# A change to a kernel

A Trainium2 kernel in Tile. Each change is traced through the code before it is run; then its result is given, and at the end why.

## The inputs

From the reference program:

~~~python
D_MODEL = 1024
BATCH = 1
SEQ = 512
DEPTH = 2
CHUNK = 64
N_MIXERS = 2
N_SB_LAYERS = (DEPTH + 1) // 2
N_TM_LAYERS = DEPTH // 2
SB_HEADS = 16
SB_HEAD_DIM = D_MODEL // SB_HEADS
SB_QBLOCK = 128
TM_CHUNK = 128
TM_GROUPS = 8
TM_GROUP_DIM = D_MODEL // TM_GROUPS
D_FF = -(-8 * D_MODEL // (3 * 256)) * 256
EPS = 1e-6
kernel_name = "hybrid_stickbreak_tokenmlp_swiglu"
_drawn_inputs = setup_inputs
def setup_inputs(seed: int = 0) -> dict:
    key = jax.random.key(seed)
    ks = jax.random.split(key, 24)
    D = D_MODEL
    def nrm(k, shape, s):
        return jax.random.normal(k, shape, jnp.float32) * s
    return {
        "x": nrm(ks[0], (BATCH, SEQ, D), 1.0),
        "c": nrm(ks[1], (BATCH, D), 1.0),
        "mix_ada_w": nrm(ks[2], (DEPTH, D, 3 * D), 0.5 * D ** -0.5),
        "mix_ada_b": nrm(ks[3], (DEPTH, 3 * D), 0.02),
        "mix_pre_g": 1.0 + nrm(ks[4], (DEPTH, D), 0.02),
        "mix_post_g": 1.0 + nrm(ks[5], (DEPTH, D), 0.02),
        "sb_w_qkv": nrm(ks[6], (N_SB_LAYERS, D, 3 * D), D ** -0.5),
        "sb_w_o": nrm(ks[7], (N_SB_LAYERS, D, D), D ** -0.5),
        "tm_w_in": nrm(ks[8], (N_TM_LAYERS, D, 2 * D), D ** -0.5),
        "tm_ln_g": 1.0 + nrm(ks[9], (N_TM_LAYERS, D), 0.02),
        "tm_w_s": nrm(ks[10], (N_TM_LAYERS, TM_GROUPS, TM_CHUNK, TM_CHUNK), TM_CHUNK ** -0.5),
        "tm_b_s": 1.0 + nrm(ks[11], (N_TM_LAYERS, TM_GROUPS, TM_CHUNK), 0.02),
        "tm_w_out": nrm(ks[12], (N_TM_LAYERS, D, D), D ** -0.5),
        "ffn_ada_w": nrm(ks[13], (DEPTH, D, 3 * D), 0.5 * D ** -0.5),
        "ffn_ada_b": nrm(ks[14], (DEPTH, 3 * D), 0.02),
        "ffn_pre_g": 1.0 + nrm(ks[15], (DEPTH, D), 0.02),
        "ffn_post_g": 1.0 + nrm(ks[16], (DEPTH, D), 0.02),
        "ffn_w_gate": nrm(ks[17], (DEPTH, D, D_FF), D ** -0.5),
        "ffn_w_up": nrm(ks[18], (DEPTH, D, D_FF), D ** -0.5),
        "ffn_w_down": nrm(ks[19], (DEPTH, D_FF, D), D_FF ** -0.5),
    }
def setup_inputs(seed=0):
    import zlib
    import numpy as np
    out = dict(_drawn_inputs(seed))
    spreads = {}
    factors = {'mix_pre_g': 5.84,
     'mix_post_g': 6.536,
     'tm_ln_g': 59.49,
     'tm_b_s': 52.241,
     'ffn_pre_g': 5.039,
     'ffn_post_g': 22.288}
    for name, (base, spread) in spreads.items():
        noise = np.random.default_rng([zlib.crc32(name.encode()), seed]).standard_normal(out[name].shape)
        drawn = base * np.exp(spread * noise) if base else spread * noise
        out[name] = __import__('jax').numpy.asarray(drawn.astype(out[name].dtype))
    for name, factor in factors.items():
        out[name] = (out[name] * factor).astype(out[name].dtype)
    return out
~~~

## The kernel

This version passes the check below.

~~~python
from contextlib import ExitStack
import numpy as np
import concourse.bass as bass
import concourse.tile as tile
from concourse import mybir
from concourse._compat import with_exitstack
F32 = mybir.dt.float32
F32R = mybir.dt.float32r
AF = mybir.ActivationFunctionType
ALU = mybir.AluOpType
P = 128
T = 512
NT = T // P
D = 1024
KD = D // P
DFF = 2816
KF = DFF // P
NPAIR = 8
EPS = 1e-6
@with_exitstack
def trunk(ctx: ExitStack, tc: tile.TileContext, A: dict, out: bass.AP):
    nc = tc.nc
    consts = ctx.enter_context(tc.tile_pool(name="consts", bufs=1))
    wraw = ctx.enter_context(tc.tile_pool(name="wraw", bufs=2))
    wpool = ctx.enter_context(tc.tile_pool(name="wpool", bufs=5))
    adas = ctx.enter_context(tc.tile_pool(name="adas", bufs=1))
    npool = ctx.enter_context(tc.tile_pool(name="npool", bufs=2))
    small = ctx.enter_context(tc.tile_pool(name="small", bufs=4))
    s4 = ctx.enter_context(tc.tile_pool(name="s4", bufs=28))
    dram = ctx.enter_context(tc.tile_pool(name="dram", bufs=1, space=bass.MemoryType.DRAM))
    psum = ctx.enter_context(tc.tile_pool(name="psum", bufs=1, space=bass.MemoryType.PSUM))
    uid = [0]
    last_sqrt = [None]
    last_act = [None]
    def nm(s):
        uid[0] += 1
        return f"{s}_{uid[0]}"
    def slot(dt, name, a=2, b=512):
        return s4.tile([P, a, b], dt, tag="s4", name=nm(name))
    def bank(name, tag="b"):
        return psum.tile([P, 512], F32, tag=tag, bufs=6 if tag == "b" else 2, name=nm(name))
    act = nc.scalar
    pe = {"prev": None, "chain": False}
    class Written:
        def __init__(self, engine):
            self.engine, self.prev, self.chain = engine, None, False
        def __getattr__(self, name):
            f = getattr(self.engine, name)
            def call(*a, **k):
                b = f(*a, **k)
                if self.chain and self.prev is not None:
                    order(b, self.prev)
                self.prev = b
                return b
            return call
    dve = Written(nc.vector)
    def pe_op(b):
        if pe["chain"] and pe["prev"] is not None:
            order(b, pe["prev"])
        pe["prev"] = b
    def order(b, before):
        tc.add_manual_dep(
            b.ins, before.ins.name,
            mybir.DependencyInfo(mybir.DependencyClass.NoSync, mybir.DependencyReason.DATA),
            reason="order",
        )
    def mm(o, l, r, start, stop, after=None):
        b = nc.tensor.matmul(o, l, r, start=start, stop=stop, skip_group_check=True)
        pe_op(b)
        if after is not None:
            order(b, after)
    last_tp = [None]
    def transpose(o, i):
        last_tp[0] = nc.tensor.transpose(o, i, ident)
        pe_op(last_tp[0])
    def mm3(o, lh, ll, rh, rl, start, stop):
        mm(o, lh, rh, start, False)
        mm(o, lh, rl, False, False)
        mm(o, ll, rh, False, stop)
    def load(dst, src):
        nc.sync.dma_start(out=dst, in_=src)
    def split(hi, lo, src, hi_dve=False):
        if hi_dve:
            dve.tensor_copy(hi, src)
        else:
            act.activation(hi, src, AF.Copy)
        dve.tensor_tensor(lo, src, hi.bitcast(F32), ALU.subtract)
    stream = []
    got = []
    turn = [-1]
    wpools = [(wpool, 5)]
    fwork = {}
    raws = []
    def wload():
        src, a, b, key = stream[len(raws)]
        if src is None:
            raws.append(block_loads(key[1]))
            return
        raw = wraw.tile([P, a, b], F32, tag="raw", name=nm("raw"))
        load(raw[:], src)
        raws.append(raw)
    def wemit():
        n = len(got)
        src, a, b, key = stream[n]
        if len(raws) == n:
            wload()
        if src is None:
            if len(raws) == n + 1 < len(stream) and stream[n + 1][0] is None:
                wload()
            got.append(blocks(*raws[n]))
            return
        raw = raws[n]
        if dve.chain and len(raws) == n + 1 and stream[n + 1][0] is not None:
            wload()
        h, l = wtile(a, b)
        split(h[:], l[:], raw[:])
        got.append((h, l))
    def wtile(a, b):
        turn[0] = (turn[0] + 1) % sum(c for _, c in wpools)
        pool = wpools[0][0] if turn[0] < wpools[0][1] else wpools[1][0]
        return (
            pool.tile([P, a, b], F32R, tag="wh", name=nm("wh")),
            pool.tile([P, a, b], F32R, tag="wl", name=nm("wl")),
        )
    def block_loads(idx):
        x = wraw.tile([P, KD, P], F32, tag="raw", name=nm("rawx"))
        y = fwork["raw"].tile([P, KD, P], F32, tag="raw2", name=nm("rawy"))
        load(x[:], A["wx"][idx])
        load(y[:], A["wy"][idx])
        return x, y
    def blocks(xr, yr):
        fp = fwork["pool"]
        x = wtile(KD, P)
        split(x[0][:], x[1][:], xr[:])
        b21 = [fp.tile([P, 4, P], F32R, tag=f"b21{i}", name=nm("b21")) for i in range(2)]
        split(b21[0][:], b21[1][:], yr[:, 0:4, :])
        f13 = fp.tile([P, KD, P], F32, tag="f13", name=nm("f13"))
        dve.tensor_tensor(
            f13[:].rearrange("p (a k) f -> p a (k f)", a=2),
            xr[:].rearrange("p (a k) f -> p a (k f)", a=2),
            yr[:, 4:8, :].rearrange("p (a k) f -> p a (k f)", a=1).to_broadcast([P, 2, 512]),
            ALU.add,
        )
        t13 = wtile(KD, P)
        split(t13[0][:], t13[1][:], f13[:])
        f24 = fp.tile([P, KD, P], F32, tag="f24", bufs=1, name=nm("f24"))
        dve.tensor_tensor(f24[:, 0:4, :], f13[:, 0:4, :], xr[:, 4:8, :], ALU.add)
        dve.tensor_tensor(f24[:, 4:8, :], f24[:, 0:4, :], yr[:, 0:4, :], ALU.add)
        t24 = wtile(KD, P)
        split(t24[0][:], t24[1][:], f24[:])
        def half(t, i):
            return lambda k: (t[0][:, 4 * i + k, :], t[1][:, 4 * i + k, :])
        return {
            "B11": half(x, 0), "B22": half(x, 1), "B21": half(b21, 0),
            "T1": half(t13, 0), "T3": half(t13, 1), "T2": half(t24, 0), "T4": half(t24, 1),
        }
    taken = [0]
    def wget(src, look=3):
        n = taken[0]
        taken[0] += 1
        while len(got) < min(n + 1 + look, len(stream)):
            wemit()
        assert stream[n][3] == src, (stream[n][3], src)
        return got[n]
    def wadd(key, a, b, *idx):
        ap = A[key]
        stream.append((ap[idx], a, b, (key,) + idx))
    NH = 3
    NU = 5
    wadd("wv", 2, 512, 0, 0)
    wadd("wqk", 8, P, 0, 0)
    wadd("wqk", 8, P, 0, 1)
    for j in range(1, 4):
        wadd("wv", 2, 512, 0, j)
    for j in range(4):
        wadd("wv", 2, 512, 1, j)
    for i in range(1, NPAIR):
        wadd("wqk", 8, P, i, 0)
        wadd("wqk", 8, P, i, 1)
    for k in range(KD):
        wadd("wo", 1, D, k)
    for l in range(2):
        for f in range(NH):
            wadd("wgu", 8, P, l, f, 0)
            wadd("wgu", 8, P, l, f, 1)
        for f in range(NH, KF):
            stream.append((None, 0, 0, ("blocks", (l, f - NH))))
        for f in range(KF):
            wadd("wdown", 1, D, l, f)
        if l == 0:
            for m in range(NU):
                wadd("win_u", 8, P, m)
            for hf in range(2):
                for j in range(4):
                    wadd("win_v", 2, 512, hf, j)
            for m in range(NU, KD):
                wadd("win_u", 8, P, m)
            for k in range(KD):
                wadd("wout", 1, D, k)
    st0 = tc.tile_pool(name="st0", bufs=1)
    stp = st0.__enter__()
    def ada0_raw(b, q):
        nk, n = (4, 256) if b < 2 else (2, 512)
        raw = stp.tile([P, nk, n], F32, tag="ra", bufs=8, name=nm("ada0"))
        load(raw[:], A["ada0s"][b, q] if b < 2 else A["ada0p"][b - 2, q])
        return raw
    cT = consts.tile([P, KD], F32, name="cT")
    load(cT[:], A["c"])
    x0, a0 = [], []
    for tt in range(NT):
        xt = slot(F32, "x0", 1, 1024)
        load(xt[:, 0, :], A["x"][tt * P : (tt + 1) * P, :])
        x0.append(xt[:, 0, :])
        if tt == 0:
            identt = consts.tile([P, P], F32, name="identt")
            load(identt[:], A["consts"][:, 0, :])
            cols = consts.tile([P, 4, KD], F32, name="cols")
            load(cols[:], A["cols"])
        elif tt == 3:
            a0.extend(ada0_raw(0, q) for q in range(2))
    wload()
    a1 = [ada0_raw(1, q) for q in range(2)]
    wload()
    ident = identt[:]
    ones_r = consts.tile([P, P], F32R, name="ones")[:]
    epsb = consts.tile([P, 1], F32, name="epsb")
    dve.memset(epsb[:], EPS)
    oneb = consts.tile([P, 1], F32, name="oneb")
    dve.memset(oneb[:], 1.0)
    sc = consts.tile([P, KD], F32, name="sc")
    last_act[0] = act.activation(sc[:], cT[:], AF.Silu)
    with tc.issue_after(last_act[0].ins):
        nc.scalar.preload_act_table_set("sqrt_and_others")
    lng = cols[:, 3, :]
    def ada_stt(acc, w, kk):
        dve.scalar_tensor_tensor(
            acc, w, sc[:, kk : kk + 1], acc, ALU.mult, ALU.add
        )
    ada = {}
    class Bg:
        def __init__(self, *parts, slots=False):
            self.slots = slots
            self.bank = lambda: bank("adaps", "p")
            self.parts = [
                (n, int(s), int(s) + (n != "G"), {"G": 2, "A": 1, "B": 0}[n]) for n, s in parts
            ]
            self.gen = self.run()
            self.todo = [(s, part, k) for _, _, s, part in self.parts for k in range(KD)]
            self.raws = []
        def ahead(self, n):
            while len(self.raws) < n:
                raw = fwork["raw"].tile([P, D], F32, tag="raw2", name=nm("rawada"))[:]
                load(raw, A["ada"][self.todo.pop(0)])
                self.raws.append(raw)
        def run(self):
            for name, at, s, part in self.parts:
                acc = slot(F32, name, 1, D)[:, 0, :]
                ada[name, at] = acc
                nc.gpsimd.memset(acc, 0.0)
                load(acc[0:1, :], A["adab"][s, part])
                for k in range(KD):
                    if self.slots:
                        raw = slot(F32, "rawada", 1, D)[:, 0, :]
                        load(raw, A["ada"][s, part, k])
                        yield
                    else:
                        self.ahead(1 + (k + 1 < KD or name != self.parts[-1][0]))
                        raw = self.raws.pop(0)
                    ada_stt(acc, raw, k)
                    if not self.slots:
                        yield
            for name, at, s, part in self.parts:
                acc = ada[name, at]
                if part:
                    row = A["pre_g"] if part == 1 else A["post_g"]
                    g = slot(F32, "g", 1, D)[:, 0, :]
                    load(g, row[s : s + 1, :].to_broadcast([P, D]))
                for b in range(2):
                    c = slice(b * 512, (b + 1) * 512)
                    h = adas.tile([P, 512], F32R, tag="acch", name=nm("acch"))
                    l = adas.tile([P, 512], F32R, tag="accl", name=nm("accl"))
                    split(h[:], l[:], acc[:, c])
                    yield
                    yield
                    ps = self.bank()
                    mm(ps[:], ones_r, h[:], True, False, last_tp[0])
                    mm(ps[:], ones_r, l[:], False, True)
                    if part == 0:
                        act.activation(acc[:, c], ps[:], AF.Copy)
                    elif part == 1:
                        dve.scalar_tensor_tensor(acc[:, c], ps[:], 1.0, g[:, c], ALU.add, ALU.mult)
                    else:
                        dve.tensor_tensor(acc[:, c], ps[:], g[:, c], ALU.mult)
        def step(self, n=1):
            while n and next(self.gen, self) is not self:
                n -= 1
            return n
    def rms(part, first=None):
        bias = epsb
        if first is not None:
            bias = small.tile([P, 1], F32, tag="ss", name=nm("ss"))
            dve.tensor_scalar(bias[:], first, 1.0 / D, EPS, ALU.mult, ALU.add)
        sd = small.tile([P, 1], F32, tag="sd", name=nm("sd"))
        last_sqrt[0] = act.activation(sd[:], part, AF.Sqrt, bias=bias[:], scale=1.0 / D)
        r = small.tile([P, 1], F32, tag="r", name=nm("r"))
        return sd, r
    def new_hT():
        return [
            (slot(F32R, "hTh"), slot(F32R, "hTl")) for _ in range(KD // 2)
        ]
    def hTk(hT, k, lo, n):
        h, l = hT[k // 2]
        return h[:, k % 2, lo : lo + n], l[:, k % 2, lo : lo + n]
    def hB(hT, k, lo, n):
        h, l = hT[lo // 256, k // 4]
        lo %= 256
        return h[:, k % 4, lo : lo + n], l[:, k % 4, lo : lo + n]
    def boundary(s, tt, y, xin, hT, S, tag):
        halves = [slice(0, 512), slice(512, D)]
        sq = [small.tile([P, 1], F32, tag=f"sq{hf}", name=nm("sq")) for hf in range(2)]
        t = npool.tile([P, D], F32, tag="n", name=nm("t"))
        for hf, c in enumerate(halves):
            act.activation(junk[:, c], y[hf][:], AF.Square, accum_out=sq[hf][:])
            if hf == 1:
                sd, r2 = rms(sq[1][:], sq[0][:])
            dve.tensor_tensor(t[:, c], y[hf][:], ada["G", s][:, c], ALU.mult)
        dve.reciprocal(r2[:], sd[:])
        x = xin(tt)
        if s == 3:
            for c in halves:
                dve.scalar_tensor_tensor(x[:, c], t[:, c], r2[:, 0:1], x[:, c], ALU.mult, ALU.add)
                load(out[tt * P : (tt + 1) * P, c], x[:, c])
            return
        dve.scalar_tensor_tensor(x[:], t[:], r2[:, 0:1], x[:], ALU.mult, ALU.add)
        xd[tt] = dram.tile([P, D], F32, tag=f"x{tt}", bufs=2, name=nm("xd"))
        nc.gpsimd.dma_start(out=xd[tt][:], in_=x)
        sx = small.tile([P, 1], F32, tag="sx", name=nm("sx"))
        act.activation(junk[:], x[:], AF.Square, accum_out=sx[:])
        sd, r1 = rms(sx[:])
        dve.tensor_tensor(t[:], x[:], ada["A", s], ALU.mult)
        dve.reciprocal(r1[:], sd[:])
        dve.scalar_tensor_tensor(t[:], t[:], r1[:, 0:1], ada["B", s], ALU.mult, ALU.add)
        late = []
        for q in range(2):
            ps = bank("tp", tag)
            for k in range(4):
                kk = q * 4 + k
                transpose(ps[:, k * P : (k + 1) * P], t[:, kk * P : (kk + 1) * P])
            a = ps[:].rearrange("p (a b) -> p a b", a=4)
            if tt % 2 == 0:
                hT[tt // 2, q] = (slot(F32R, "hTh", 4, 256), slot(F32R, "hTl", 4, 256))
            c = slice(tt % 2 * P, (tt % 2 + 1) * P)
            th, tl = hT[tt // 2, q]
            split(th[:, :, c], tl[:, :, c], a)
            if S is not None and tt < 2:
                if tt == 0:
                    S["c", q] = slot(F32, "c", 4, 256)
                act.activation(S["c", q][:, :, tt * P : (tt + 1) * P], a, AF.Copy)
            late.append(a)
        return lambda: sums(S, tt, late)
    def sums(S, tt, a):
        if S is None or tt < 2:
            return
        c = slice((tt - 2) * P, (tt - 1) * P)
        if tt == 2:
            for n in "3214":
                S[n] = (slot(F32R, "Sh", 4, 256), slot(F32R, "Sl", 4, 256))
        f, g = [npool.tile([P, 2, 4, P], F32, tag="n", name=nm("fs")) for _ in range(2)]
        c0, c1 = [S["c", q][:, :, c] for q in range(2)]
        def part(n, f):
            split(S[n][0][:, :, c], S[n][1][:, :, c], f)
        dve.tensor_tensor(f[:, 0], c0, a[0], ALU.subtract)
        dve.scalar_tensor_tensor(f[:, 1], f[:, 0], -1.0, a[1], ALU.mult, ALU.subtract)
        dve.tensor_tensor(g[:, 0], f[:, 1], c0, ALU.add)
        part("1", g[:, 0])
        part("2", f[:, 1])
        dve.tensor_tensor(g[:, 1], f[:, 1], c1, ALU.add)
        part("4", g[:, 1])
        part("3", f[:, 0])
    xd = {}
    def x_load(tt):
        t = slot(F32, "x", 1, D)[:, 0, :]
        load(t, xd[tt][:] if tt in xd else A["x"][tt * P : (tt + 1) * P, :])
        return t
    def out_proj(s, nk, get_act, wkey, J, bg, hT, nxt=(), pre=None, S=None, steps=0, bg2=None):
        last = 0 if steps else 3
        mid = min(nk - J, -(-8 * len(bg.parts) // steps) + 1) if steps else None
        yp = None
        y = [[None, None] for _ in range(NT)]
        def step(k, tt, a, w, halves=(0, 1)):
            for hf in halves:
                if k == 0 or k == mid and tt == last:
                    y[tt][hf] = bank("y", "p" if tt == last else "b")
                mm3(
                    y[tt][hf][:],
                    a[0][:, tt * P : (tt + 1) * P], a[1][:, tt * P : (tt + 1) * P],
                    w[0][:, 0, hf * 512 : (hf + 1) * 512],
                    w[1][:, 0, hf * 512 : (hf + 1) * 512],
                    k == 0 or k == mid and tt == last, k == nk - 1 or k + 1 == mid and tt == last,
                )
        npre = 0
        if pre is not None:
            npre = len(pre["w"])
            for tt in pre["y"]:
                y[tt] = pre["y"][tt]
        for k in range(nk - J):
            a = get_act(k)
            w = pre["w"][k] if k < npre else wget(wkey(k))
            for tt in range(NT):
                if k >= npre or tt not in pre["y"]:
                    step(k, tt, a, w)
            bg.step(steps)
            if bg2 is not None and mid is not None and k >= mid:
                bg2.step(1)
            if k + 1 == mid:
                yp = slot(F32, "yp")
                for hf in range(2):
                    act.activation(yp[:, hf, :], y[last][hf][:], AF.Copy)
                bg.step(99)
        bg.step(99)
        tail = [
            (k, get_act(k), wget(wkey(k), J + 1 if k == nk - J else 0))
            for k in range(nk - J, nk)
        ]
        sqrt_table()
        xs = {tt: x_load(tt) for tt in range(2)}
        xin = xs.get
        for tt in range(NT):
            for hf in range(2):
                for k, a, w in tail:
                    step(k, tt, a, w, (hf,))
            if tt == last and yp is not None:
                for hf in range(2):
                    dve.tensor_tensor(yp[:, hf, :], y[tt][hf][:], yp[:, hf, :], ALU.add)
                y[tt] = [yp[:, hf, :] for hf in range(2)]
            if tt < 2:
                boundary(s, tt, y[tt], xin, hT, S, "p" if last == 0 else "b")
                xs[tt + 2] = x_load(tt + 2)
        evacs, late = [], []
        for n, tt in enumerate((2, 3)):
            if nxt:
                evacs.append(nxt[n]())
            late.append(boundary(s, tt, y[tt], xin, hT, S, "p" if tt == 3 else "b"))
        if nxt:
            evacs.append(nxt[2]())
            with tc.issue_after(last_sqrt[0].ins):
                for f in evacs:
                    f()
        if hT is not None:
            for f in late:
                f()
    def sqrt_table():
        with tc.issue_after(last_act[0].ins):
            nc.scalar.preload_act_table_set("sqrt_and_others")
    bg = Bg("G0", "A0", "B0")
    b1 = consts.tile([P, KD], F32, name="b1")
    dve.tensor_scalar(b1[:], cols[:, 0, :], 1.0, None, ALU.add)
    xhT = [slot(F32, "xhT") for _ in range(4)]
    def norm0(tt):
        xt = x0[tt]
        junk = npool.tile([P, D], F32, tag="n", name=nm("junk"))
        sx = small.tile([P, 1], F32, tag="sx", name=nm("sx"))
        act.activation(junk[:], xt, AF.Square, accum_out=sx[:])
        sd, r1 = rms(sx[:])
        dve.reciprocal(r1[:], sd[:])
        dve.tensor_scalar(xt, xt, r1[:, 0:1], None, ALU.mult)
    def turn0(tt):
        xt = x0[tt]
        for q in range(2):
            ps = bank("tp0")
            for k in range(4):
                kk = q * 4 + k
                transpose(ps[:, k * P : (k + 1) * P], xt[:, kk * P : (kk + 1) * P])
            for k2 in range(2):
                dst = xhT[q * 2 + k2][:, :, tt * P : (tt + 1) * P]
                src = ps[:, k2 * 256 : (k2 + 1) * 256].rearrange("p (a b) -> p a b", a=2)
                if q and tt < 2:
                    dve.tensor_copy(dst, src)
                else:
                    act.activation(dst, src, AF.Copy)
    hT = new_hT()
    V = [[slot(F32, "V") for _ in range(2)] for _ in range(2)]
    def v_step(vb, hf, k, w):
        for part in range(2):
            v_part(vb, k, w, part)
    def v_part(vb, k, w, part):
        for tt in range(NT):
            h = hTk(hT, k, tt * P, P)[part]
            for e in range(2 - part):
                mm(
                    vb[tt][:], h, w[e][:, k % 2, :], k == 0 and part + e == 0,
                    k == KD - 1 and part == 1,
                )
    def v_evac(vb, hf):
        for tt in range(NT):
            act.activation(V[hf][tt // 2][:, tt % 2, :], vb[tt][:], AF.Copy)
    onec = oneb[:, 0:1]
    def ada0_sum(raws, n, nk, tag="acch"):
        acc = adas.tile([P, 512], F32, tag=tag, name=nm("acc"))
        nc.gpsimd.memset(acc[:, :n], 0.0)
        for q, raw in enumerate(raws):
            for k in range(nk):
                ada_stt(acc[:, :n], raw[:, k, :], q * nk + k)
        return acc
    def cols0(acc, n):
        ps = bank("ab0", "p")
        for i in range(n):
            mm(ps[:, i : i + 1], acc[:, i * P : (i + 1) * P], onec, True, True)
        return ps
    def h0(ps, i, k):
        Ac = small.tile([P, 1], F32, tag="Ac", name=nm("Ac"))
        Bc = small.tile([P, 1], F32, tag="Bc", name=nm("Bc"))
        dve.tensor_scalar(
            Ac[:], ps[:, i : i + 1], b1[:, k : k + 1], cols[:, 2, k : k + 1], ALU.add, ALU.mult
        )
        dve.tensor_scalar(Bc[:], ps[:, i + 1 : i + 2], cols[:, 1, k : k + 1], None, ALU.add)
        xk = xhT[k // 2][:, k % 2, :]
        h, l = hTk(hT, k, 0, T)
        act.activation(h, xk, AF.Identity, scale=Ac[:], bias=Bc[:])
        act.activation(xk, xk, AF.Identity, scale=Ac[:], bias=Bc[:])
        dve.tensor_tensor(l, xk, h.bitcast(F32), ALU.subtract)
    wv0, wqk0 = [], []
    def qk0_step(k):
        for w, pb in zip(wqk0, (pq0, pk0)):
            h, l = hTk(hT, k, 0, T)
            mm3(pb[:], w[0][:, k, :], w[1][:, k, :], h, l, k == 0, k == KD - 1)
    for tt in range(NT):
        norm0(tt)
        turn0(tt)
    acc = ada0_sum(a0, 256, 4)
    wv0.append(wget(("wv", 0, 0), 0))
    a2 = [ada0_raw(2, q) for q in range(4)]
    h0(cols0(acc, 2), 0, 0)
    acc = ada0_sum(a1, 256, 4, "accl")
    wqk0.append(wget(("wqk", 0, 0), 0))
    vb = [bank("v0") for _ in range(NT)]
    pq0, pk0 = bank("pq"), bank("pk")
    v_part(vb, 0, wv0[0], 0)
    h0(cols0(acc, 2), 0, 1)
    v_part(vb, 0, wv0[0], 1)
    wqk0.append(wget(("wqk", 0, 1), 0))
    wload()
    acc = ada0_sum(a2, 512, 2)
    for b in range(1, 4):
        if b > 1:
            v_step(vb, 0, 2 * b - 2, wv0[b - 1])
        qk0_step(2 * b - 2)
        an = [ada0_raw(b + 2, q) for q in range(4)] if b < 3 else []
        if b == 1:
            v_step(vb, 0, 1, wv0[0])
        ps = cols0(acc, 4)
        h0(ps, 0, 2 * b)
        wv0.append(wget(("wv", 0, b), 0))
        h0(ps, 2, 2 * b + 1)
        if b < 3:
            wload()
            acc = ada0_sum(an, 512, 2, ("acch", "accl")[b % 2])
        if b > 1:
            v_step(vb, 0, 2 * b - 1, wv0[b - 1])
        qk0_step(2 * b - 1)
    for k in (6, 7):
        v_step(vb, 0, k, wv0[3])
        qk0_step(k)
    cc = stp.tile([P, P], F32, name="cc")
    load(cc[:], A["consts"][:, 2, :])
    act.activation(ones_r, cc[:], AF.Copy)
    st0.__exit__(None, None, None)
    fwork["raw"] = ctx.enter_context(tc.tile_pool(name="wraw2", bufs=2))
    v_evac(vb, 0)
    o8 = []
    with tc.tile_pool(name="att", bufs=1) as att, tc.tile_pool(name="att2", bufs=6) as att2:
        qk = {}
        own = [slice(0, 64), slice(64, P)]
        qlow = att.tile([P, 2, 2, T], F32R, name="qlow")
        for h in range(2):
            nc.gpsimd.memset(qlow[own[1 - h], :, h, :].bitcast(F32), 0.0)
        def evac_q(i, pq):
            q = slot(F32R, "q")
            for h in range(2):
                act.activation(q[own[h], h, :], pq[own[h], :], AF.Copy, scale=0.125)
            for h in range(2):
                dve.scalar_tensor_tensor(
                    qlow[own[h], i % 2, h, :], pq[own[h], :], 0.125,
                    q[own[h], h, :].bitcast(F32), ALU.mult, ALU.subtract,
                )
            for h in range(2):
                act.activation(q[own[1 - h], h, :], pq[own[h], :], AF.Copy, scale=0.125)
            qk[i] = [q]
        def evac_k(i, pk):
            kt = slot(F32R, "k")
            for h in range(2):
                act.activation(kt[own[h], h, :], pk[own[h], :], AF.Copy)
            for h in range(2):
                dve.tensor_tensor(
                    kt[own[1 - h], h, :], pk[own[h], :], kt[own[h], h, :].bitcast(F32),
                    ALU.subtract,
                )
            qk[i].append(kt)
        early = {"y": {3: [None, None], 2: [None, None]}, "w": []}
        def filler():
            for i in range(1, NPAIR):
                for e, evac in enumerate((evac_q, evac_k)):
                    pb = bank("pqk", "p")
                    w = wget(("wqk", i, e))
                    for k in range(KD):
                        h, l = hTk(hT, k, 0, T)
                        mm3(pb[:], w[0][:, k, :], w[1][:, k, :], h, l, k == 0, k == KD - 1)
                        if k == KD - 1:
                            evac(i, pb)
                        yield
            early["w"].extend(wget(("wo", k), 0) for k in range(NEARLY))
            for tt, y in early["y"].items():
                tok = slice(tt * P, (tt + 1) * P)
                for k, w in enumerate(early["w"]):
                    for hf in range(2):
                        if k == 0:
                            y[hf] = bank("y", "p" if tt == 3 else "b")
                        c = slice(hf * 512, (hf + 1) * 512)
                        mm3(
                            y[hf][:], o8[k][:, 0, tok], o8[k][:, 1, tok],
                            w[0][:, 0, c], w[1][:, 0, c], k == 0, False,
                        )
                        yield
        NEARLY = 4
        FIRST = (4, 4, 6)
        FILLS = ((2, 3, 2, 3, 2, 3, 1),) * 5 + (
            (2, 2, 2, 2, 2, 2, 0), (1, 2, 1, 2, 1, 1, 0), (3, 0, 2, 0, 2, 1, 0),
        )
        SUMS = ((0, 1, 0, 1, 0, 0, 0),) * 6 + ((1, 1, 1, 1, 1, 1, 0), (1, 0, 1, 0, 1, 1, 0))
        fgen = filler()
        def fill(n, at=None):
            for j in range(n):
                next(fgen, None)
                if j == at:
                    bg.step(1)
        tri = att.tile([P, T + 4], F32, name="tri")
        nc.gpsimd.memset(tri[:], 0.0)
        nc.gpsimd.memset(tri[:, :1], 1.0)
        load(tri[:, 1 : P + 1], A["consts"][:, 1, :])
        left = att.tile([P, 2, T + 4], F32, name="left")
        nc.gpsimd.memset(left[:], 1.0)
        def attend(i):
            weights = {}
            vc = slice(i % 4 * P, (i % 4 + 1) * P)
            vhf = i // 4
            def layout(js):
                offs, N = {}, 0
                for j in js:
                    offs[j] = N
                    N += T - P * j
                return offs, N
            def scores(js):
                q, kt = qk[i]
                offs, N = layout(js)
                for h in range(2):
                    for j in js:
                        o, n = offs[j], T - P * j
                        js_ = slice(j * P, (j + 1) * P)
                        mm(
                            zb[h][:, o : o + n], q[:, h, js_], kt[:, h, j * P : T],
                            j == js[0], False,
                        )
                        mm(
                            zb[h][:, o : o + n], qlow[:, i % 2, h, js_], kt[:, h, j * P : T],
                            False, True,
                        )
                wide = js[0] != 2
                g = att.tile(
                    [P, 2, T + 4 if wide else 260], F32, tag=f"ga{wide}",
                    bufs=3 if wide else 1, name=nm("ga"),
                )
                with tc.issue_after(table.ins):
                    for h in range(2):
                        last_act[0] = act.activation(g[:, h, :N], zb[h][:, :N], AF.Sigmoid, scale=-1.0)
                for h in range(2):
                    for e, j in enumerate(js):
                        o, n = offs[j], T - P * j
                        dve.tensor_tensor_scan(
                            left[:, h, o + 1 : o + e + 1 + n], g[:, h, o - e : o + n],
                            tri[:, 1 - e : n + 1], 1.0, ALU.mult, ALU.max,
                        )
                M = N + len(js) - 1
                dve.tensor_tensor(g[:, :, :M], left[:, :, :M], left[:, :, 1 : M + 1], ALU.subtract)
                for e, j in enumerate(js):
                    weights[j] = (g, offs[j] + e)
            turned = {}
            def flip(blocks, h):
                ps = tw[h]
                n = 0
                for jj, js in blocks:
                    for j in js:
                        g, o = weights[j]
                        o += (jj - j) * P
                        transpose(ps[:, n : n + P], g[:, h, o : o + P])
                        n += P
                ar = att2.tile([P, T], F32, tag="ar", name=nm("ar"))
                act.activation(ar[:, :n], ps[:, :n], AF.Copy)
                turned[blocks, h] = ar
            def values():
                for blocks in (LATE, *EARLY):
                    n = 0
                    for jj, js in blocks:
                        w = len(js) * P
                        for h in range(2):
                            mm(
                                av[own[h], js[0] * P : js[0] * P + w],
                                V[vhf][jj // 2][:, jj % 2, vc][:, own[h]],
                                turned[blocks, h][:, n : n + w],
                                blocks is LATE and n == 0, blocks is EARLY[1] and jj == 3,
                            )
                        n += w
            def finish():
                o = slot(F32R, "o")
                o8.append(o)
                split(o[:, 0, :], o[:, 1, :], av[:])
            return scores, flip, values, finish
        with tc.issue_after(last_sqrt[0].ins):
            table = nc.scalar.preload_act_table_set("sigmoid_and_others")
        pe["chain"] = dve.chain = True
        evac_q(0, pq0)
        evac_k(0, pk0)
        B31, B2, B0 = (3, 1), (2,), (0,)
        LATE = ((2, (2,)), (3, (2, 3)))
        EARLY = ((0, (0,)), (1, (0, 1))), ((2, (0, 1)), (3, (0, 1)))
        vb = [bank("v1") for _ in range(NT)]
        zb = [bank("z") for _ in range(2)]
        bg.bank = None
        cur = attend(0)
        for k in range(KD):
            if k % 2 == 0:
                wv = wget(("wv", 1, k // 2))
            v_step(vb, 1, k, wv)
            if k in (1, 4):
                cur[0](B31 if k == 1 else B2)
            bg.step(1)
        v_evac(vb, 1)
        tw = [bank("tw") for _ in range(2)]
        av = bank("av")
        spare = bank("spare")
        bg.bank = lambda: spare
        fill(6, 1)
        cur[0](B0)
        for n in FIRST:
            fill(n, 1)
        for i in range(NPAIR):
            scores, flip, values, finish = cur
            more = i + 1 < NPAIR
            if more:
                cur = attend(i + 1)
            F = iter(zip(FILLS[i], SUMS[i]))
            def rest():
                n, sums = next(F)
                fill(n)
                bg.step(sums)
            for group, js in zip((LATE, *EARLY), (B31, B2, B0)):
                flip(group, 0)
                flip(group, 1)
                rest()
                if more:
                    cur[0](js)
                rest()
            values()
            finish()
            rest()
        for _ in fgen:
            bg.step(1)
        bg.step(99)
        pe["chain"] = dve.chain = False
    wpool2 = ctx.enter_context(tc.tile_pool(name="wpool2", bufs=1))
    wpools.append((wpool2, 1))
    def act_split(src):
        t = slot(F32R, "as")
        split(t[:, 0, :], t[:, 1, :], src)
        return t[:, 0, :], t[:, 1, :]
    jpool = ctx.enter_context(tc.tile_pool(name="jpool", bufs=1))
    junk = jpool.tile([P, D], F32, name="junk")
    fpool = ctx.enter_context(tc.tile_pool(name="fpool", bufs=2))
    fwork["pool"] = fpool
    class Ffn:
        def __init__(self, s, li, hT, S):
            self.s, self.li, self.hT, self.S = s, li, hT, S
            self.act = []
            self.ws = {}
        def w(self, f, look):
            if f not in self.ws:
                self.ws[f] = [wget(("wgu", self.li, f, e), look) for e in range(2)]
            return self.ws[f]
        def unit(self, f, lo, n, look=3):
            w = self.w(f, look)
            g = bank("gu")
            gp, up = g[:, :n], g[:, n:]
            for pb, ww in ((gp, w[0]), (up, w[1])):
                for k in range(KD):
                    h, l = hB(self.hT, k, lo, n)
                    mm3(pb, ww[0][:, k, :], ww[1][:, k, :], h, l, k == 0, k == KD - 1)
            def evac():
                if f // 2 == len(self.act):
                    self.act.append(slot(F32, "act"))
                st = fpool.tile([P, 768], F32, tag="e", name=nm("silu"))
                last_act[0] = act.activation(st[:, :n], gp, AF.Silu)
                dve.tensor_tensor(
                    self.act[f // 2][:, f % 2, lo : lo + n], st[:, :n], up, ALU.mult
                )
            return evac
        def first(self):
            return [lambda f=f: self.unit(f, 0, 256, 2) for f in range(NH)]
        def seven(self, f):
            W = wget(("blocks", (self.li, f - NH)), 1)
            R1, R2, R3 = [bank(n)[:, :256] for n in ("r1", "r2", "r3")]
            S = {n: (lambda k, t=self.S[n]: (t[0][:, k, :], t[1][:, k, :])) for n in "1234"}
            S["A11"] = lambda k: hB(self.hT, k, 0, 256)
            S["A12"] = lambda k: hB(self.hT, k + 4, 0, 256)
            S["A22"] = lambda k: hB(self.hT, k + 4, 256, 256)
            def product(o, a, b, start, stop):
                for k in range(4):
                    h, l = S[a](k)
                    wh, wl = W[b](k)
                    mm3(o, wh, wl, h, l, start and k == 0, stop and k == 3)
            e = fpool.tile([P, 3, 256], F32, tag="e", name=nm("e"))
            gu = npool.tile([P, 2, T], F32, tag="n", name=nm("gu"))
            lo, hi = slice(0, 256), slice(256, T)
            s1, u1, s5 = [e[:, i, :] for i in range(3)]
            product(R1, "A11", "B11", True, False)
            act.activation(s1, R1, AF.Copy)
            product(R2, "A12", "B21", True, True)
            dve.tensor_tensor(gu[:, 0, lo], R2, s1, ALU.add)
            product(R3, "1", "T1", True, False)
            act.activation(s5, R3, AF.Copy)
            product(R1, "2", "T2", False, False)
            act.activation(u1, R1, AF.Copy)
            product(R3, "4", "B22", False, True)
            dve.tensor_tensor(gu[:, 1, lo], R3, u1, ALU.subtract)
            product(R1, "3", "T3", False, False)
            dve.tensor_tensor(gu[:, 1, hi], s5, R1, ALU.subtract)
            def rest():
                product(R1, "A22", "T4", False, True)
                act.activation(gu[:, 0, lo], gu[:, 0, lo], AF.Silu)
                last_act[0] = act.activation(gu[:, 0, hi], R1, AF.Silu)
                if f // 2 == len(self.act):
                    self.act.append(slot(F32, "act"))
                dve.tensor_tensor(
                    self.act[f // 2][:, f % 2, :], gu[:, 0, :], gu[:, 1, :], ALU.mult
                )
            return rest
        def run(self, bg0, bg, bg2, steps, nhT, nxt, nS=None):
            for f in range(NH):
                self.unit(f, 256, 256)()
            for f in range(NH, KF):
                self.seven(f)()
                if f % 3:
                    bg0.step(1)
            bg0.step(99)
            out_proj(
                self.s, KF, lambda k: act_split(self.act[k // 2][:, k % 2, :]),
                lambda k: ("wdown", self.li, k), 4, bg, nhT, nxt, None, nS, steps, bg2,
            )
    u4 = []
    def u_unit(hT, m, lo, n, w):
        ub = bank("u")
        for k in range(KD):
            for c in range(0, n, 256):
                h, l = hB(hT, k, lo + c, 256)
                mm3(
                    ub[:, c : c + 256], w[0][:, k, :], w[1][:, k, :], h, l,
                    k + c == 0, k == KD - 1,
                )
        def evac():
            if m // 2 == len(u4):
                u4.append(slot(F32, "u"))
            last_act[0] = act.activation(
                u4[m // 2][:, m % 2, lo : lo + n], ub[:, :n], AF.Gelu_apprx_tanh
            )
        return evac
    uw = {}
    STEPS = 2
    def u_first(hT, ms):
        ev = []
        for m in ms:
            uw[m] = wget(("win_u", m), 1)
            ev.append(u_unit(hT, m, 0, 256, uw[m]))
        return lambda: [e() for e in ev]
    def gmlp(bg, hT, nhT, nS, nxt):
        wsr = wraw.tile([P, KD, P], F32, tag="raw", name="wsr")
        load(wsr[:], A["ws"])
        nc.gpsimd.memset(wsr[0:64, :, 64:P], 0.0)
        wsh = slot(F32R, "wsh", KD, P)
        wsl = slot(F32R, "wsl", KD, P)
        split(wsh[:], wsl[:], wsr[:])
        bsb = slot(F32, "bsb", KD, P)
        load(bsb[:].rearrange("p a b -> p (a b)"), A["bs"].to_broadcast([P, D]))
        for m in range(NU):
            u_unit(hT, m, 256, 256, uw[m])()
        vt = [slot(F32, "vt", 1, 1024) for _ in range(NT)]
        vn = []
        def v_mm(vb, tt, k, w):
            a, b = hB(hT, k, tt * P, P)
            mm3(vb[tt][:], a, b, w[0][:, k % 2, :], w[1][:, k % 2, :], k == 0, k == KD - 1)
        def v_gelu(vb, tt, hf):
            act.activation(
                vt[tt][:, 0, hf * 512 : (hf + 1) * 512], vb[tt][:], AF.Gelu_apprx_tanh
            )
        vb = [bank("v") for _ in range(NT)]
        for k in range(KD):
            if k % 2 == 0:
                wv = wget(("win_v", 0, k // 2))
            for tt in range(NT):
                v_mm(vb, tt, k, wv)
            bg.step(STEPS)
        for tt in range(NT):
            v_gelu(vb, tt, 0)
        vb = [bank("v") for _ in range(NT)]
        for k in range(4):
            if k % 2 == 0:
                wv = wget(("win_v", 1, k // 2))
            for tt in range(NT):
                v_mm(vb, tt, k, wv)
            bg.step(STEPS)
        bg.step(99)
        tail = [wget(("win_v", 1, j)) for j in (2, 3)]
        st = small.tile([P, NT, 2, 6], F32, tag="bns", bufs=1, name=nm("bns"))
        mv = small.tile([P, NT, 2], F32, tag="mv", bufs=1, name=nm("mv"))
        for tt in range(NT):
            for k in range(4, KD):
                v_mm(vb, tt, k, tail[k // 2 - 2])
            v_gelu(vb, tt, 1)
            for hf in range(2):
                dve.bn_stats(st[:, tt, hf, :], vt[tt][:, 0, hf * 512 : (hf + 1) * 512])
            dve.bn_aggr(mv[:, tt, :], st[:, tt, :, :])
        sd = small.tile([P, NT], F32, tag="sd4", bufs=1, name=nm("sd4"))
        act.activation(sd[:], mv[:, :, 1], AF.Sqrt, bias=epsb[:])
        r = small.tile([P, NT], F32, tag="r4", bufs=1, name=nm("r4"))
        dve.reciprocal(r[:], sd[:])
        for tt in range(NT):
            dve.tensor_scalar(
                vt[tt][:, 0, :], vt[tt][:, 0, :], mv[:, tt, 0:1], r[:, tt : tt + 1],
                ALU.subtract, ALU.mult,
            )
            vn.append((slot(F32R, "vnh", 1, 1024), slot(F32R, "vnl", 1, 1024)))
            split(vn[tt][0][:, 0, :], vn[tt][1][:, 0, :], vt[tt][:, 0, :])
        def mix(m):
            um = u4[m // 2][:, m % 2, :]
            sv = bank("sv")
            for n in range(NT):
                mm3(
                    sv[:, n * P : (n + 1) * P],
                    vn[n][0][:, 0, m * P : (m + 1) * P], vn[n][1][:, 0, m * P : (m + 1) * P],
                    wsh[:, m, :], wsl[:, m, :], True, True,
                )
            t = fpool.tile([P, 768], F32, tag="e", name=nm("svt"))[:, :T]
            dve.scalar_tensor_tensor(
                t.rearrange("p (n t) -> p n t", n=NT),
                sv[:].rearrange("p (n t) -> p n t", n=NT), lng[:, m : m + 1],
                bsb[:, m : m + 1, :].to_broadcast([P, NT, P]), ALU.mult, ALU.add,
            )
            dve.tensor_tensor(um, um, t, ALU.mult)
        for m in range(NU, KD):
            u_unit(hT, m, 0, T, wget(("win_u", m)))()
        sp = []
        pre = {"w": [], "y": {0: [None, None], 3: [None, None]}}
        def part(k):
            w = wget(("wout", k), 2)
            pre["w"].append(w)
            for tt, y in pre["y"].items():
                for hf in range(2):
                    if k == 0:
                        y[hf] = bank("y", "p" if tt == 3 else "b")
                    c = slice(hf * 512, (hf + 1) * 512)
                    tok = slice(tt * P, (tt + 1) * P)
                    mm3(
                        y[hf][:], sp[k][0][:, tok], sp[k][1][:, tok],
                        w[0][:, 0, c], w[1][:, 0, c], k == 0, False,
                    )
        for m in range(KD):
            mix(m)
            sp.append(act_split(u4[m // 2][:, m % 2, :]))
            if m >= 4:
                part(m - 4)
        out_proj(
            2, KD, lambda k: sp[k], lambda k: ("wout", k), 4, bg, nhT, nxt, pre, nS,
        )
    hT1, hT2, hT3 = {}, {}, {}
    S1, S3 = {}, {}
    f0, f1 = Ffn(1, 0, hT1, S1), Ffn(3, 1, hT3, S3)
    out_proj(
        0, KD, lambda k: (o8[k][:, 0, :], o8[k][:, 1, :]), lambda k: ("wo", k),
        4, bg, hT1, f0.first(), early, S1,
    )
    bg2 = Bg("A2", "B2")
    f0.run(
        Bg("G1", slots=True), Bg("A1", "B1", "G2"), bg2, 2, hT2,
        [lambda a=a: u_first(hT2, range(a, min(a + 2, NU))) for a in range(0, NU, 2)],
    )
    gmlp(bg2, hT2, hT3, S3, f1.first())
    f1.run(Bg("G3", slots=True), bg2, None, 0, None, ())
def _layout(i):
    f = np.ascontiguousarray
    def fout(w):
        m = w.shape[1] // P
        return w.reshape(KD, P, m, P).transpose(2, 1, 0, 3)
    def blocks(a, b):
        return (
            np.concatenate([a[:, :, :4], b[:, :, 4:]], 2),
            np.concatenate([a[:, :, 4:], b[:, :, :4]], 2),
        )
    def slabs(w):
        return w.reshape(-1, P, 1, w.shape[1])
    def vhalf(w):
        return w.reshape(4, 2, P, 2, 512).transpose(3, 0, 2, 1, 4)
    a = {}
    a["x"] = i["x"][0][::-1]
    a["c"] = i["c"][0].reshape(KD, P).T
    wqkv = i["sb_w_qkv"][0]
    a["wqk"] = np.stack([fout(wqkv[:, :D]), fout(wqkv[:, D : 2 * D])], 1)
    a["wv"] = vhalf(wqkv[:, 2 * D :])
    a["wo"] = slabs(i["sb_w_o"][0])
    gu = [(fout(i["ffn_w_gate"][l]), fout(i["ffn_w_up"][l])) for l in range(2)]
    a["wgu"] = np.stack([np.stack([g[:3], u[:3]], 1) for g, u in gu])
    a["wx"], a["wy"] = [np.stack(t) for t in zip(*[blocks(g[3:], u[3:]) for g, u in gu])]
    a["wdown"] = np.stack([slabs(i["ffn_w_down"][l]) for l in range(2)])
    a["win_u"] = fout(i["tm_w_in"][0][:, :D])
    a["win_v"] = vhalf(i["tm_w_in"][0][:, D:])
    a["wout"] = slabs(i["tm_w_out"][0])
    a["ws"] = i["tm_w_s"][0][:, ::-1, ::-1].transpose(2, 0, 1)
    a["bs"] = i["tm_b_s"][0][:, ::-1].reshape(1, D)
    ada, adab = [], []
    for l in range(2):
        for n in ("mix", "ffn"):
            w, b = i[n + "_ada_w"][l], i[n + "_ada_b"][l]
            ada.append(w.reshape(KD, P, 3, D).transpose(2, 0, 1, 3))
            adab.append(b.reshape(3, 1, D))
    a["ada"], a["adab"] = np.stack(ada), np.stack(adab)
    w = i["mix_ada_w"][0].reshape(KD, P, 3, KD, P)
    t = np.stack([w[:, :, 1], w[:, :, 0]], 3)
    s = t[:, :, :2].reshape(2, 4, P, 2, 256)
    a["ada0s"] = s.transpose(3, 0, 2, 1, 4)
    s = t[:, :, 2:].reshape(4, 2, P, 3, 512)
    a["ada0p"] = s.transpose(3, 0, 2, 1, 4)
    a["pre_g"] = np.stack([i["mix_pre_g"][0], i["ffn_pre_g"][0], i["mix_pre_g"][1], i["ffn_pre_g"][1]])
    a["post_g"] = np.stack(
        [i["mix_post_g"][0], i["ffn_post_g"][0], i["mix_post_g"][1], i["ffn_post_g"][1]]
    )
    b0 = i["mix_ada_b"][0]
    a["cols"] = np.stack(
        [
            b0[D : 2 * D].reshape(KD, P).T, b0[:D].reshape(KD, P).T,
            i["mix_pre_g"][0].reshape(KD, P).T, i["tm_ln_g"][0].reshape(KD, P).T,
        ],
        1,
    )
    r = np.arange(P)
    one = np.ones((P, P), np.float32)
    a["consts"] = np.stack(
        [
            np.eye(P, dtype=np.float32),
            np.where(r[:, None] >= r[None, :], one, 0 * one),
            one,
        ],
        1,
    )
    return {k: f(v) for k, v in a.items()}
def kernel(**inputs):
    import concourse.bacc as bacc
    from concourse.bass_utils import run_bass_kernel_spmd
    i = {k: np.asarray(v) for k, v in inputs.items()}
    nc = bacc.Bacc("TRN2", target_bir_lowering=False, num_devices=1, dynamic_dma_scratch_size=1024)
    arrays, aps = {}, {}
    for k, v in _layout(i).items():
        arrays["in_" + k] = v
        aps[k] = nc.dram_tensor("in_" + k, v.shape, mybir.dt.from_np(v.dtype), kind="ExternalInput").ap()
    out = nc.dram_tensor("out_0", (T, D), F32, kind="ExternalOutput").ap()
    with tile.TileContext(nc) as tc:
        trunk(tc, aps, out)
    r = run_bass_kernel_spmd(nc, [arrays], core_ids=[0])
    return np.ascontiguousarray(r.results[0]["out_0"][::-1]).reshape(1, T, D)
~~~

## The check

Each version is built for the chip and then run in the instruction-level simulator with its race detector on. The run must end, and the outputs must be finite and agree with the reference within bounds. A version can fail by a data race, a semaphore race, a deadlock, NaN or inf, wrong values, a read of memory that it has not written, or a refusal by the build. The simulator fills memory that was never written with NaN and refuses most reads of bytes that still belong to an earlier tile. Tile gives a tile its slot at its first write; tiles of one tag take their slots in the order in which the code first writes them, while other ready work may be reordered; a deadlock over slots is found when the kernel is built.

## Change 1, to the kernel above

~~~diff
--- before.py
+++ after.py
@@ -661,7 +661,7 @@
                             j == js[0], False,
                         )
                         mm(
-                            zb[h][:, o : o + n], qlow[:, i % 2, h, js_], kt[:, h, j * P : T],
+                            zb[h][:, o : o + n], qlow[:, (i + 1) % 2, h, js_], kt[:, h, j * P : T],
                             False, True,
                         )
                 wide = js[0] != 2
~~~

### Trace

1. The diff has one hunk, in `scores` inside `attend(i)`. The stationary operand of the second score matmul changes from `qlow[:, i % 2, h, js_]` to `qlow[:, (i + 1) % 2, h, js_]`. It touches the SBUF tile `qlow`, shape [128, 2, 2, 512], pool `att`, index of dim 1. The output `zb[h]`, the moving operand `kt`, the flags, tags and pools stay as they were.

2. Legality. The new operand is a [128, 128] F32R slice of the same tile, starting at partition 0, with index 0 or 1 in a dim of size 2. It is in bounds, in SBUF, and no allocation grows.

3. Writers of `qlow`. There are two.
- `nc.gpsimd.memset(qlow[own[1 - h], :, h, :].bitcast(F32), 0.0)`: for h=0 partitions 64..127, for h=1 partitions 0..63, both parities.
- In `evac_q(i, pq)`: `dve.scalar_tensor_tensor(qlow[own[h], i % 2, h, :], ...)`: for h=0 partitions 0..63, for h=1 partitions 64..127, parity `i % 2` only.
The memset therefore leaves `qlow[own[h], p, h, :]` unwritten until an `evac_q` of parity p runs.

4. Order of the code for pair 0. After `pe["chain"] = dve.chain = True` come `evac_q(0, pq0)` and `evac_k(0, pk0)`, which fill parity 0. Then `cur = attend(0)` and the loop over k: `if k in (1, 4): cur[0](B31 if k == 1 else B2)`. At k=1, `scores((3, 1))` runs with i=0, so the new index is (0+1) % 2 = 1.

5. Has parity 1 been written by then? Its writer is `evac_q(1, ...)`, called only in `filler()`. `fgen = filler()` creates the generator, and only `fill` advances it before the closing loop. The first call, `fill(6, 1)`, stands after the k loop and after `v_evac(vb, 1)`. `bg.step(1)` in the loop drives `Bg.run`, which never touches `qlow`. Each `next(fgen)` emits one k step, and `evac(i, pb)` runs at `k == KD - 1`, the eighth step. `fill(6, 1)` gives six steps, `cur[0](B0)` follows, and the first `FIRST` entry, `fill(4, 1)`, reaches step eight. All three `scores` calls of pair 0 precede `evac_q(1)` in the code.

6. First read, with numbers. `layout((3, 1))` gives offs {3: 0, 1: 128}, N = 128 + 384 = 512. For h=0, j=3: `js_` = 384:512, and the second `mm` loads `qlow[:, 1, 0, 384:512]` on all 128 partitions. Partitions 64..127 hold the memset zeros. Partitions 0..63 have had no write under this tile. The pool `att` opens after `st0.__exit__`, so those bytes either belong to an earlier tile (such as an `ra` tile of `st0`) or were never written at all.

7. Can the scheduler move `evac_q(1)` ahead of this read? Tile records dependencies from the access history as traced, so the later DVE write of parity 1 becomes a write after these reads and waits for them. The chain also fixes it: `pe_op` orders the pair-1 `mm3` calls after the score matmuls, the Trainium skill, TensorE: Matmul & The Clock Gate, states that matmuls start and end in program order, and `evac_q(1)` needs the finished `pb`. The unwritten read happens on every schedule.

8. Race or deadlock? The new edges are: read after the memset, read after `evac_q(i - 1)`, and `evac_q(i + 1)` after the reads. Each points from earlier code to later code, with both chains in code order, so no cycle forms. `qlow` is a single tile with one slot, so no slot wait changes. Tile emits semaphores for these tracked accesses.

9. Later trips. The filler count before the main loop is 6 + 4 + 4 + 6 = 20 steps: pair 1 complete (16 steps) and four steps of q for pair 2. In trip i=0, `cur[0](B31)` for pair 1 comes after two more steps, total 22, and reads parity 0, still holding pair 0's low part. `evac_q(2)` arrives at step 24, within the next `rest` of 3 steps, so B2 and B0 of pair 1 read pair 2's low part. Middle trips mix pairs i-1 and i+1 in this way. Pair 7 reads parity 0, pair 6's data. These values are finite, the small remainder of q after rounding to F32R, and belong to the wrong heads, giving a small score error.

10. Weighing. First and certain: pair 0's score matmul reads `qlow[0:64, 1, 0, 384:512]` before any write. If the bytes belong to an earlier tile, the simulator refuses the read. If they are fresh NaN fill and the read is let through, NaN enters `zb` and then the Sigmoid; which case holds depends on addresses that the printed lines do not give. The wrong low parts of step 9 come later. The forecast is a stop on a read of unwritten memory.

Verdict before the run: it reads memory that it has not written, or goes out of bounds (chance of passing: 2 in 100).

### Result

The version read memory that it had not written, or went out of bounds.

~~~text
RuntimeError: Attempt to read data for sbuf tensor qlow_574 (id: 106) accessed memory that's potentially conflicting with
  - ada0_94_407 (line 204, id: 90)
~~~

## Trying a fix

Steps 6 and 10 found this: qlow_574 (id 106) is read where nothing wrote it, over bytes of ada0_94_407 (line 204, id 90), an `ra` tile of `st0`. The repair must make `evac_q` write the parity that `scores` reads, which also cures step 9.

~~~diff
--- before.py
+++ after.py
@@ -581,5 +581,5 @@
             for h in range(2):
                 dve.scalar_tensor_tensor(
-                    qlow[own[h], i % 2, h, :], pq[own[h], :], 0.125,
+                    qlow[own[h], (i + 1) % 2, h, :], pq[own[h], :], 0.125,
                     q[own[h], h, :].bitcast(F32), ALU.mult, ALU.subtract,
                 )
~~~

Pair 0 now writes and reads parity 1, pair 1 parity 0, and so on, so each score matmul meets its own pair's low part. The memset covers the other 64 partitions of both parities. Writer and reader only swap the two indices: sizes, instruction counts and the distance between reuses stay those of the passing kernel, and `qlow` has no other reader. A second hidden fault is unlikely. Chance of passing: 98 in 100.

The patched version passed the check.

The run bears out that writing the parity that `scores` reads is enough; the patched version was not run on a chip. The patch cures the fault: the changed line stays, both indices are now `(i + 1) % 2`, and pair i uses the half other than before the change. It adds no order, and no overlap is given up. `scores` holds the one read of `qlow`, so no other place needs mending.

## Why change 1 failed

The deciding rule is the simulator's, as the check states it: most reads of bytes that still belong to an earlier tile are refused, this score matmul's read among them.

Before the change, `evac_q(0, pq0)` stood ahead of the first `scores` in the code and wrote the parity that it read, while the memset supplied the other 64 partitions. For later pairs the same index `i % 2` in writer and reader kept each pair's low part with its own scores.

By the code, a chip would be harmed too: stale bytes would be multiplied with `kt` and added into `zb` for pair 0 (not run).

The trace in hindsight. Steps 3 to 6 decided it. The counts 20, 22 and 24 of step 9 hold.

Step 8 needs a limit: "`evac_q(i + 1)` after the reads" holds for all of pair 0 and for B31 of pairs 1 to 6. Their B2 and B0 reads follow that write, as step 9 shows for pair 1. The absence of a cycle still holds.

The result settles the doubt of steps 6 and 10: the bytes belonged to an `ada0` tile, not to fresh NaN fill. No run measured the "small score error" of step 9, since the failing version stopped earlier and the patched version pairs writer and reader again.

To carry over. When the parity index of a read from a two-parity tile is shifted, run the first trip by hand: find which parity and partitions have been written at that point in code order, counting the steps of any generator that holds the writer, and check what a partial memset really covers.
